# A change to a kernel

A Trainium2 kernel in Tile. Each change is traced through the code before it is run; then its result is given, and at the end why.

## The inputs

From the reference program:

~~~python
D_MODEL = 1024
BATCH = 1
SEQ = 256
DEPTH = 2
POOL_WINDOWS = (2, 4, 8, 16)
N_POOL_GROUPS = len(POOL_WINDOWS)
POOL_WIDTH = D_MODEL // 2
POOL_GROUP = POOL_WIDTH // N_POOL_GROUPS
RET_HEADS = 4
RET_QK_DIM = 64
RET_V_DIM = 128
RET_WIDTH = RET_HEADS * RET_V_DIM
RET_CHUNK = 128
ROPE_BASE = 10000.0
AB_SPLITS = (POOL_WIDTH,
             POOL_WIDTH + RET_HEADS * RET_QK_DIM,
             POOL_WIDTH + 2 * RET_HEADS * RET_QK_DIM,
             POOL_WIDTH + 2 * RET_HEADS * RET_QK_DIM + RET_WIDTH)
AB_IN = POOL_WIDTH + 2 * RET_HEADS * RET_QK_DIM + 2 * RET_WIDTH
AB_OUT_IN = POOL_WIDTH + RET_WIDTH
HGRN_HEADS = 8
HGRN_EXPAND = 128
HGRN_FDIM = HGRN_HEADS * HGRN_EXPAND
HGRN_V_DIM = D_MODEL // HGRN_HEADS
HGRN_CHUNK = 32
C_SPLITS = (HGRN_FDIM, 2 * HGRN_FDIM, 2 * HGRN_FDIM + D_MODEL)
C_IN = 2 * HGRN_FDIM + 2 * D_MODEL
PEER_HEADS = 8
PEER_NKEYS = 128
PEER_EXPERTS = PEER_NKEYS * PEER_NKEYS
PEER_KEY_DIM = 256
PEER_HALF = PEER_KEY_DIM // 2
def setup_inputs(seed=0):
    out = dict(first_inputs(seed))
    for name, value in second_inputs(seed + 1).items():
        if name != "x":
            out[name + "_2"] = value
    return out
def setup_inputs(seed=0):
    import zlib
    import numpy as np
    out = dict(_drawn_inputs(seed))
    spreads = {}
    factors = {'pool_scale': 3.306, 'ret_norm_g': 3.698, 'hgrn_norm_g': 4.118}
    for name, (base, spread) in spreads.items():
        noise = np.random.default_rng([zlib.crc32(name.encode()), seed]).standard_normal(out[name].shape)
        drawn = base * np.exp(spread * noise) if base else spread * noise
        out[name] = jnp.asarray(drawn.astype(out[name].dtype))
    for name, factor in factors.items():
        out[name] = (out[name] * factor).astype(out[name].dtype)
    return out
~~~

## The kernel

This version passes the check below. Parts that the changes do not touch are left out, as marked.

~~~python
import math
from contextlib import ExitStack, nullcontext
import numpy as np
import concourse.bass as bass
import concourse.tile as tile
from concourse import mybir
from concourse.masks import make_identity
from concourse._compat import with_exitstack
F32 = mybir.dt.float32
F32R = mybir.dt.float32r
F16 = mybir.dt.float16
U32 = mybir.dt.uint32
AF = mybir.ActivationFunctionType
ALU = mybir.AluOpType
AX = mybir.AxisListType.X
P = 128
T = 256
NT = 2
D = 1024
KT = D // P
META = 16
L = META + T
NCHUNK = 64
HEADS = 8
TOPK = 16
ALPHA = 4 ** 0.25
LN_EPS = 1e-5
EPS = 1e-6
LOWEST = -3.0e38
TG = 8
GSCALE = 1024.0
URGENT = 400
POOL_EVERY = 3
TAIL = 4
NEXT = 1
BG_TOP = 1250
BG_GATE = 1250
HALVES = slice(0, 512), slice(512, 1024)
class Kern:
    def __init__(self, ctx, tc, a):
        self.tc, self.nc, self.a = tc, tc.nc, a
        pool = lambda name, bufs, **kw: ctx.enter_context(tc.tile_pool(name=name, bufs=bufs, **kw))
        self.const = pool("const", 1)
        self.slots = pool("slots", 4)
        self.ring = pool("ring", 2)
        self.xt = pool("xt", 1)
        self.res = pool("res", 1)
        self.ohp = pool("ohp", 2)
        self.small = pool("small", 2)
        self.dram = pool("dram", 2, space=bass.MemoryType.DRAM)
        self.pacc = pool("pacc", 4, space=bass.MemoryType.PSUM)
        self.pmm = pool("pmm", 4, space=bass.MemoryType.PSUM)
        self.queue = []
        nc = self.nc
        self.ident = self.const.tile([P, P], F32, name="ident")
        make_identity(nc, self.ident)
        self.eps_ln = self.const.tile([P, 1], F32, name="eps_ln")
        nc.vector.memset(self.eps_ln, LN_EPS)
        self.eps_rms = self.const.tile([P, 1], F32, name="eps_rms")
        nc.vector.memset(self.eps_rms, EPS)
    def tables(self):
        nc = self.nc
        self.iota_exp = self.const.tile([P, P, TG], F16, name="iota_exp")
        self.iota16 = self.const.tile([P, TOPK], F32, name="iota16")
        nc.gpsimd.dma_start(out=self.iota16, in_=self.a["c_iota"][0:TOPK].partition_broadcast(P))
        ior = self.small.tile([P, P], F32, name="ior", bufs=1)
        nc.gpsimd.dma_start(out=ior, in_=self.a["c_iota"].partition_broadcast(P))
        nc.gpsimd.tensor_copy(self.iota_exp, ior.unsqueeze(2).to_broadcast([P, P, TG]))
    def mm(self):
        return self.pmm.tile([P, 512], F32, tag="mm", name="mm")
    def acc(self):
        return [self.pacc.tile([P, 512], F32, tag="acc", name="acc") for _ in range(2)]
    def slot(self):
        return Carve(self.slots.tile([P, 8192], F32, tag="slot", name="slot"))
    def xsplit_tiles(self):
        xh = self.xt.tile([P, KT, L], F32R, tag="xh", name="xh")
        xl = self.xt.tile([P, KT, L], F32R, tag="xl", name="xl")
        return xh, xl
    def tick(self):
        for g in list(self.queue):
            if next(g, self) is self:
                self.queue.remove(g)
    def drain(self):
        while self.queue:
            self.tick()
    def paced(self, work, budget):
        credit = 0.0
        while True:
            credit += budget
            with self.tc.issue_after(self.last.ins):
                while credit > 0:
                    c = next(work, self)
                    if c is self:
                        return
                    if not c:
# ... lines 96 to 98 left out
            yield
    def behind(self, ins):
        return self.tc.issue_after(ins.ins) if ins is not None else nullcontext()
    def later(self, work):
        while True:
            with self.behind(self.last), self.behind(self.last_hi), self.behind(self.last_load):
                if next(work, self) is self:
                    return
            yield
    def split(self, hi, lo, src, scale=None):
        nc = self.nc
        if scale is None:
            self.last_copy = nc.scalar.copy(hi, src)
            return nc.vector.tensor_sub(lo, src, hi)
        else:
            nc.scalar.activation(hi, src, AF.Copy, scale=scale)
            return nc.vector.scalar_tensor_tensor(lo, src, scale, hi.bitcast(F32), op0=ALU.mult, op1=ALU.subtract)
    def feed(self, plan):
        self.pool_every = 0
        def pieces():
            n = 0
            for dram, ends in plan:
                for c in range(dram.shape[0]):
                    r = self.ring.tile([P, 1024], F32, tag="raw", name="raw", bufs=4)
                    i = c - (dram.shape[0] - TAIL)
                    if ends and i >= 0:
                        if i == 0:
                            tail = self.slot().take([TAIL, 2, 1024]).bitcast(F32R)
                        hi, lo = tail[:, i, 0], tail[:, i, 1]
                    else:
                        hi = self.ring.tile([P, 1024], F32R, tag="hi", name="hi", bufs=3)
                        lo = self.ring.tile([P, 1024], F32R, tag="lo", name="lo", bufs=3)
                    self.last_load = self.nc.sync.dma_start(out=r, in_=dram[c])
                    n += 1
                    if self.pool_every and n % self.pool_every == 0:
                        self.nc.scalar.copy(hi, r)
                        self.nc.gpsimd.tensor_sub(lo, r, hi)
                    else:
                        self.last = self.split(hi, lo, r)
                        self.last_hi = self.last_copy
                    yield hi, lo
        self.pieces = pieces()
        self.ahead = []
    def look(self, n, after=None):
        with ExitStack() as st:
            if after is not None:
                st.enter_context(self.tc.issue_after(after.ins))
            while len(self.ahead) < n:
                self.ahead.append(next(self.pieces, None))
    def wsplit(self, k=None):
        self.look(3)
        t = self.ahead.pop(0)
        return t if k is None else tuple(x.rearrange("p (k n) -> p k n", k=k) for x in t)
    def to_dmajor(self, xh, xl, src, off, rows, scale_cols=None):
        nc = self.nc
        n = src.shape[-1] // P
        per = min(512 // rows, n)
        last = None
        for k0 in range(0, n, per):
            ps = self.mm()
            m = min(per, n - k0)
            for i in range(m):
                k = k0 + i
                nc.tensor.transpose(ps[:, i * rows:(i + 1) * rows], src[:, k * P:(k + 1) * P],
                                    self.ident[:rows, :rows])
            if scale_cols is None:
                v = ps[:, :m * rows].rearrange("p (k t) -> p k t", k=m)
                last = self.split(xh[:, k0:k0 + m, off:off + rows], xl[:, k0:k0 + m, off:off + rows], v)
            else:
                for i in range(m):
                    k = k0 + i
                    last = self.split(xh[:, k, off:off + rows], xl[:, k, off:off + rows],
                                      ps[:, i * rows:(i + 1) * rows], scale=scale_cols[:, k:k + 1])
        return last
    def mm3(self, out, lhs, rhs, first, last):
        (ah, al), (bh, bl) = lhs, rhs
        nc = self.nc
        nc.tensor.matmul(out, ah, bh, start=first, stop=False)
        nc.tensor.matmul(out, ah, bl, start=False, stop=False)
        return nc.tensor.matmul(out, al, bh, start=False, stop=last)
    def bcast_row(self, out, dram_row):
        self.nc.sync.dma_start(out=out, in_=dram_row.partition_broadcast(P))
    def rstd(self, out, var, eps, scale=1.0):
        nc = self.nc
        self.last_sqrt = nc.scalar.activation(out, var, AF.Sqrt, bias=eps[:out.shape[0]], scale=scale)
        nc.vector.reciprocal(out, out)
    def preload_sqrt(self):
        t = self.small.tile([P, 1], F32, name="warm")
        self.tc.keep_in_program_order(self.nc.scalar.activation(t, self.eps_ln, AF.Sqrt))
    def moments(self, src, rows=P):
        nc = self.nc
        st = self.small.tile([P, 2, 6], F32, name="st")
        for i in range(2):
            nc.vector.bn_stats(out=st[:rows, i], in_=src[:, i * 512:(i + 1) * 512])
        mv = self.small.tile([P, 2], F32, name="mv")
        nc.vector.bn_aggr(out=mv[:rows], in_=st[:rows].rearrange("p a b -> p (a b)"))
        return mv
    def scale_rows(self, y, src, tb, scale, row, op):
        nc = self.nc
        if tb:
            return nc.vector.scalar_tensor_tensor(y, src, scale, row, op0=ALU.mult, op1=op)
        nc.scalar.mul(y, src, scale)
        return nc.gpsimd.tensor_tensor(y, y, row, op=op)
    def turn(self, x, n, after):
        for tb in range(NT):
            with self.behind(after), self.behind(self.last_sqrt), self.behind(self.last_mm):
                for i, e in enumerate(HALVES):
                    last = self.to_dmajor(x[0][:, 4 * i:], x[1][:, 4 * i:], n[:, tb, e], META + tb * P, P)
        self.look(3, last)
        return last
    def layer_norm(self, h, pre, gb, x, then=None, n=None):
        nc = self.nc
        st = [self.small.tile([P, 2, 6], F32, name="st") for _ in range(NT)]
        def add(tb, i):
            hv = h[:, tb, HALVES[i]]
            nc.vector.scalar_tensor_tensor(hv, hv, ALPHA, pre[tb][i], op0=ALU.mult, op1=ALU.add)
            return nc.vector.bn_stats(out=st[tb][:, i], in_=hv)
        def scale(tb):
            mv = self.small.tile([P, 2], F32, name="mv")
            rs = self.small.tile([P, 1], F32, name="rs")
            nc.vector.bn_aggr(out=mv, in_=st[tb].rearrange("p a b -> p (a b)"))
            self.last_sqrt = nc.scalar.activation(rs, mv[:, 1:2], AF.Sqrt, bias=self.eps_ln)
            last = None
            for i, e in enumerate(HALVES):
                hv = h[:, tb, e]
                with self.behind(last if tb else None):
                    nc.vector.scalar_tensor_tensor(hv, hv, mv[:, 0:1], gb[:, 0, e], op0=ALU.subtract, op1=ALU.mult)
                if i == 0:
                    nc.vector.reciprocal(rs, rs)
                last = self.scale_rows(hv, hv, tb, rs, gb[:, 1, e], ALU.add)
            return last
        with self.tc.high_priority(URGENT):
            for i in range(2):
                add(0, i)
            scale(0)
            for i in range(2):
                first = add(1, i)
            if then:
                with self.behind(first):
                    then(0)
            last = scale(1)
            if then:
                last = then(1)
            return self.turn(x, h if n is None else n, last)
    def rms_norm(self, h, row, n, tb):
        nc = self.nc
        ss = self.small.tile([P, 2], F32, name="ss2")
        for i, e in enumerate(HALVES):
            nc.scalar.activation(n[:, tb, e], h[:, tb, e], AF.Square, accum_out=ss[:, i:i + 1])
        rs = self.small.tile([P, 1], F32, name="rs")
        nc.vector.tensor_add(rs, ss[:, 0:1], ss[:, 1:2])
        self.rstd(rs, rs, self.eps_rms, scale=1.0 / D)
        for e in HALVES:
            last = self.scale_rows(n[:, tb, e], h[:, tb, e], tb, rs, row[:, e], ALU.mult)
        return last
    def rms_scale(self, src, rows=P):
        nc = self.nc
        mv = self.moments(src, rows)
        rs = self.small.tile([P, 1], F32, name="rs")
        nc.vector.scalar_tensor_tensor(rs[:rows], mv[:rows, 0:1], mv[:rows, 0:1], mv[:rows, 1:2],
                                       op0=ALU.mult, op1=ALU.add)
        self.rstd(rs[:rows], rs[:rows], self.eps_rms)
        return rs
    def load_rows(self, w, *rows):
        t = w.take([len(rows), D])
        for i, r in enumerate(rows):
            self.bcast_row(t[:, i], r)
        return t
    def spill(self, h):
        d = self.dram.tile([P, NT, D], F32, tag="h", name="hd")
        self.nc.gpsimd.dma_start(out=d, in_=h)
        return d
    def reload(self, w, d):
        h = w.take([NT, D])
        self.nc.gpsimd.dma_start(out=h, in_=d)
        return h
    def opening(self, groups):
        n = [len(g[1]) for g in groups]
        at = [0] * len(groups)
        for part in range(3):
            for i, (out, terms) in enumerate(groups):
                for a, b, p in terms:
                    if p == part:
                        self.nc.tensor.matmul(out, a, b, start=at[i] == 0, stop=at[i] == n[i] - 1)
                        at[i] += 1
    def first_tok(self, xh, xl):
        ps = [self.mm()[:, :256] for _ in range(NT)]
        ws = [self.wsplit(4) for _ in range(2)]
        groups = []
        for tb in range(NT):
            t = slice(META + tb * P, META + (tb + 1) * P)
            terms = []
            for k in range(KT):
                hi, lo = (w[:, k % 4] for w in ws[k // 4])
                terms += [(xh[:, k, t], hi, 0), (xl[:, k, t], hi, 1), (xh[:, k, t], lo, 2)]
            groups.append((ps[tb], terms))
        self.opening(groups)
        self.tick()
        self.tick()
        return ps
    def first_dm(self, xh, xl, off):
        groups = []
        for _ in range(2):
            hi, lo = self.wsplit(KT)
            terms = []
            for k in range(KT):
                terms += [(hi[:, k], xh[:, k, off:], 0), (hi[:, k], xl[:, k, off:], 1), (lo[:, k], xh[:, k, off:], 2)]
            groups.append((self.mm()[:, :L - off], terms))
        self.opening(groups)
        self.tick()
        self.tick()
        return [g[0] for g in groups]
    def proj_tok(self, xh, xl):
        ps = [self.mm()[:, :256] for _ in range(NT)]
        for kk in range(0, KT, 4):
            hi, lo = self.wsplit(4)
            for tb in range(NT):
                t = slice(META + tb * P, META + (tb + 1) * P)
                for i in range(4):
                    k = kk + i
                    self.mm3(ps[tb], (xh[:, k, t], xl[:, k, t]), (hi[:, i], lo[:, i]), k == 0, k == KT - 1)
            self.tick()
        return ps
    def proj_dm(self, xh, xl, off):
        hi, lo = self.wsplit(KT)
        ps = self.mm()[:, :L - off]
        for k in range(KT):
            self.mm3(ps, (hi[:, k], lo[:, k]), (xh[:, k, off:], xl[:, k, off:]), k == 0, k == KT - 1)
        self.tick()
        return ps
    def out_rows(self, n, y, accs, after=lambda k: None):
        def row(yk, w, tb, m, k):
            t, e = slice(tb * P, (tb + 1) * P), slice(m * 512, (m + 1) * 512)
            return self.mm3(accs[tb][m], (yk[0][:, t], yk[1][:, t]), (w[0][:, e], w[1][:, e]), k == 0, k == n - 1)
        nxt = y(0)
        for k in range(n - TAIL):
            cur, nxt = nxt, y(k + 1)
            w = self.wsplit()
            for tb in range(NT):
                for m in range(2):
                    row(cur, w, tb, m, k)
            self.tick()
            after(k)
        ys = [nxt] + [y(k) for k in range(n - TAIL + 1, n)]
        self.look(TAIL + NEXT)
        ws = [self.ahead.pop(0) for _ in range(TAIL)]
        for tb in range(NT):
            for m in range(2):
                for i in range(TAIL):
                    self.last_mm = row(ys[i], ws[i], tb, m, n - TAIL + i)
    def peer(self, xh, xl, keys, late):
        nc = self.nc
        ks = self.slot()
        sc = self.slot()
        keysT = ks.take([HEADS, 2, P])
        nc.sync.dma_start(out=keysT, in_=keys)
        qsb = [ks.take([2, T]) for _ in range(2)]
        dec = ks.take([NT, 3, P])
        ku = ks.take([NT, 2, P]).bitcast(U32)
        it = ks.take([NT, HEADS * TOPK]).bitcast(F16).rearrange("p b (h i k) -> p b h i k", h=HEADS, i=2)
        eq = ks.take([NT, P * TOPK // 2]).bitcast(F16).rearrange("p b (s k) -> p b s k", k=TOPK)
        S = sc.take([HEADS, NT, 2, P])
        V = sc.take([NT, HEADS, 2, TOPK])
        I = sc.take([NT, HEADS, 2, TOPK]).bitcast(U32)
# ... lines 363 to 366 left out
        trs = self.res.tile([P, 4, T], F16, tag="trs", name="trs")
        def top16(vals, idx, src, wk):
            n = 340 if src.shape[-1] > P else 210
            nc.vector.max(out=vals[:, 0:8], in_=src)
            yield n
            nc.vector.max_index(out=idx[:, 0:8], in_max=vals[:, 0:8], in_values=src)
            yield n
            nc.vector.match_replace(out=wk, in_to_replace=vals[:, 0:8], in_values=src, imm_value=LOWEST)
            yield n
            nc.vector.max(out=vals[:, 8:16], in_=wk)
            yield n
            nc.vector.max_index(out=idx[:, 8:16], in_max=vals[:, 8:16], in_values=wk)
            yield n
        def abreast(gens):
            while gens:
                for g in list(gens):
                    c = next(g, self)
                    if c is self:
                        gens.remove(g)
                    else:
                        yield c
        def retrieve(h):
            yield from abreast([top16(V[:, tb, h, p], I[:, tb, h, p], S[:, h, tb, p], work[:, tb, p])
                                for tb in range(NT) for p in range(2)])
            for tb in range(NT):
                nc.vector.tensor_add(cand[:, tb], V[:, tb, h, 0].unsqueeze(2).to_broadcast([P, TOPK, TOPK]),
                                     V[:, tb, h, 1].unsqueeze(1).to_broadcast([P, TOPK, TOPK]))
                yield 340
            yield from abreast([top16(best[:, tb, h], pos[:, tb, h], cand[:, tb].rearrange("p a b -> p (a b)"),
                                      work[:, tb].rearrange("p a b -> p (a b)")) for tb in range(NT)])
        def finish(tb):
            f, kt, eqt, itt = dec[:, tb], ku[:, tb], eq[:, tb], it[:, tb]
            g = f[:, 2].rearrange("p (h k) -> p h k", h=HEADS)
            sm = self.small.tile([P, HEADS, 1], F32, tag="sm", name="sm")
            nc.vector.tensor_sub(g, best[:, tb], best[:, tb, :, 0:1].to_broadcast([P, HEADS, TOPK]))
            nc.scalar.activation(g, g, AF.Exp)
            pf = pos[:, tb].rearrange("p h k -> p (h k)")
            nc.vector.tensor_single_scalar(kt[:, 0], pf, 4, op=ALU.logical_shift_right)
            nc.vector.tensor_single_scalar(kt[:, 1], pf, TOPK - 1, op=ALU.bitwise_and)
            yield 600
            nc.vector.tensor_copy(f[:, 0:2], kt)
            nc.vector.tensor_copy(itt, I[:, tb])
            yield 500
            for p in range(2):
                e4 = eqt.rearrange("p (h s) k -> p h s k", h=HEADS)
                for i in range(2):
                    s = slice(i * 64, (i + 1) * 64)
                    nc.vector.tensor_tensor(eqt[:, s], f[:, p, s].unsqueeze(2).to_broadcast([P, 64, TOPK]),
                                            self.iota16.unsqueeze(1).to_broadcast([P, 64, TOPK]), op=ALU.is_equal)
                    yield 1150
                    hs = slice(i * 4, (i + 1) * 4)
                    nc.vector.tensor_tensor(e4[:, hs], e4[:, hs],
                                            itt[:, hs, p].unsqueeze(2).to_broadcast([P, 4, TOPK, TOPK]), op=ALU.mult)
                    yield 600
                    nc.vector.tensor_reduce(out=f[:, p, s].unsqueeze(2), in_=eqt[:, s], axis=AX, op=ALU.add)
                    yield 1150
            nc.vector.tensor_reduce(out=sm, in_=g, axis=AX, op=ALU.add)
            nc.vector.reciprocal(sm, sm)
            nc.vector.tensor_scalar_mul(sm, sm, GSCALE)
            nc.vector.tensor_mul(g, g, sm.to_broadcast([P, HEADS, TOPK]))
            yield 800
            yield 0
            ps = self.mm()
            for i in range(3):
                nc.tensor.transpose(ps[:, i * P:(i + 1) * P], f[:, i], self.ident)
            c = slice(tb * P, (tb + 1) * P)
            nc.scalar.copy(trs[:, 0:2, c], ps[:, :256].rearrange("p (i t) -> p i t", i=2))
            gt = ps[:, 256:384]
            nc.vector.tensor_copy(trs[:, 2, c], gt)
            nc.vector.tensor_sub(trs[:, 3, c], gt, trs[:, 2, c])
            yield 500
        ready = []
        def retrieval():
            for h in range(HEADS):
                while len(ready) <= h:
                    yield 0
                yield from retrieve(h)
            yield from abreast([finish(0), finish(1)])
        def similar(h, q):
            qs = qsb[h % 2]
            for i in range(2):
                nc.scalar.copy(qs[:, i], q[i])
            yield
            s = self.mm().rearrange("p (t i n) -> p t i n", t=NT, i=2)
            for tb in range(NT):
                for p in range(2):
                    nc.tensor.matmul(s[:, tb, p], qs[:, p, tb * P:(tb + 1) * P], keysT[:, h, p], start=True, stop=True)
            nc.scalar.copy(S[:, h], s)
            ready.append(h)
        def product():
            ps = self.mm().rearrange("p (i t) -> p i t", i=2)
            for i in range(2):
                hi, lo = self.wsplit(KT)
                for k in range(KT):
                    self.mm3(ps[:, i], (hi[:, k], lo[:, k]), (xh[:, k, META:], xl[:, k, META:]), k == 0, k == KT - 1)
                self.tick()
            return ps
        self.queue.append(self.paced(retrieval(), BG_TOP))
        for h in range(HEADS):
            if h == 0:
                q = self.first_dm(xh, xl, META)
            else:
                q = product()
                q = [q[:, 0], q[:, 1]]
            self.queue.append(similar(h, q))
        act = [None] * 4
        half = NCHUNK // 2
        def scores(c):
            q, j = divmod(2 * c, 32)
            if j == 0:
                act[q] = self.slot().take([32, T])
            ps = product()
            nc.scalar.activation(act[q][:, j:j + 2], ps, AF.Gelu)
        def onehots(hf, tg):
            ts = slice(tg * TG, (tg + 1) * TG)
            oh2 = self.ohp.tile([P, P, TG], F16, tag="oh2", name="oh2")
            gs = [self.ohp.tile([P, 64, TG], F16, tag=f"g{i}", name="g") for i in range(2)]
# ... lines 484 to 492 left out
        def apply(hf, ts, oh2, gs):
            G = self.mm().rearrange("p (t j) -> p t j", t=TG)
            for t in range(TG):
                for i in range(2):
                    nc.tensor.matmul(G[:, t], oh2[:, :, t], gs[i][:, :, t], start=i == 0, stop=i == 1)
            for q in range(2):
                v = act[2 * hf + q][:, :, ts].rearrange("p j t -> p t j")
                nc.vector.scalar_tensor_tensor(v, G[:, :, q * 32:(q + 1) * 32], 1.0 / GSCALE, v,
                                               op0=ALU.mult, op1=ALU.mult)
        def gates(hf):
            last = None
            for tg in range(T // TG + 1):
                cur = onehots(hf, tg) if tg < T // TG else None
                yield 1700
                if last:
                    apply(hf, *last)
                    yield 700
                last = cur
        def coef(e):
            q, j = divmod(e, 32)
            ch = self.ring.tile([P, T], F32R, tag="ch", name="ch", bufs=4)
            cl = self.ring.tile([P, T], F32R, tag="cl", name="cl", bufs=4)
            self.split(ch, cl, act[q][:, j])
            return ch, cl
        for c in range(half):
            scores(c)
        self.drain()
        self.queue.append(self.paced(gates(0), BG_GATE))
        for c in range(half, NCHUNK):
            scores(c)
        self.drain()
        self.queue.append(self.paced(gates(1), BG_GATE))
        accs = [self.acc() for _ in range(NT)]
        def after(e):
            if e == NCHUNK - 3:
                self.drain()
            if e == 40:
                self.queue.append(self.later(late(accs)))
            if e == 2 * NCHUNK - 8:
                self.preload_sqrt()
        self.out_rows(2 * NCHUNK, coef, accs, after)
        return accs
    def mixer_ab(self, xh, xl):
        nc, a = self.nc, self.a
        A, B, Y = self.slot(), self.slot(), self.slot()
# ... lines 538 to 554 left out
        def rotate(dst, ps, tb):
            hv = lambda t: t.rearrange("p (h e i) -> p h e i", h=4, e=2)
            t = tmp[:, tb]
            for e in range(2):
                nc.vector.tensor_mul(hv(t)[:, :, e], hv(ps)[:, :, 1 - e],
                                     rot[:, 1, tb, e * 32:(e + 1) * 32].unsqueeze(1).to_broadcast([P, 4, 32]))
            d = dst.rearrange("p (h i) -> p h i", h=4)
            nc.vector.tensor_mul(d, ps.rearrange("p (h i) -> p h i", h=4),
                                 rot[:, 0, tb].unsqueeze(1).to_broadcast([P, 4, 64]))
            nc.vector.tensor_add(dst, dst, t)
        def retention():
            for i in range(2):
                while len(done) <= i:
                    yield
                yield
                for hp in range(2):
                    pt = self.mm()[:64].rearrange("p (h t) -> p h t", h=2)
                    for h in range(2):
                        for tb in range(NT):
# ... lines 574 to 577 left out
            for h in range(4):
                ps = self.mm()
                nc.tensor.matmul(ps[:, :T], qT[:64, 1, h, :P], qT[:64, 0, h], start=True, stop=True)
                nc.tensor.matmul(ps[:, T:384], qT[:64, 1, h, P:], qT[:64, 0, h, P:], start=True, stop=True)
                nc.vector.tensor_mul(sc[:, h, :T], ps[:, :T], dec[:, h])
                nc.vector.tensor_mul(sc[:, h, T:], ps[:, T:384], dec[:, h, :P])
                if h == 1:
                    yield
            while len(done) < 4:
                yield
            yield
            oa = self.acc()
            for tb in range(NT):
                o = oa[tb]
                for h in range(4):
                    e = slice(h * P, (h + 1) * P)
                    if tb == 0:
                        nc.tensor.matmul(o[:, e], sc[:, h, :P], v[:, 0, e], start=True, stop=True)
                    else:
                        nc.tensor.matmul(o[:, e], sc[:, h, P:T], v[:, 0, e], start=True, stop=False)
                        nc.tensor.matmul(o[:, e], sc[:, h, T:], v[:, 1, e], start=False, stop=True)
                yield
                st = self.small.tile([P, 4, 6], F32, name="hst")
                mv = self.small.tile([P, 4, 2], F32, name="hmv")
                rs = self.small.tile([P, 4, 1], F32, name="hrs")
                for h in range(4):
                    nc.vector.bn_stats(out=st[:, h], in_=o[:, h * P:(h + 1) * P])
                for h in range(4):
                    nc.vector.bn_aggr(out=mv[:, h], in_=st[:, h])
# ... lines 607 to 645 left out
        for tb in range(NT):
            nc.vector.tensor_mul(yb[:, tb], yb[:, tb], sg[:, tb])
        def after(k):
            if k == 0:
                for tb in range(NT):
                    self.to_dmajor(yt[:, 0, 4:], yt[:, 1, 4:], yb[:, tb], tb * P, P, scale_cols=col[:, 4:])
                self.preload_sqrt()
        self.out_rows(KT, lambda k: (yt[:, 0, k], yt[:, 1, k]), accs, after)
        return accs
    def lower_bounds(self, lo_b):
        nc = self.nc
        c = self.small.tile([P, 4, KT], F32, name="lbc", bufs=1)
# ... lines 658 to 674 left out
        d = self.dram.tile([2, D], F32, tag="lb", name="lb")
# ... lines 676 to 678 left out
    def mixer_c(self, xh, xl, lo_b, w):
        nc, a = self.nc, self.a
        A, C, S = self.slot(), self.slot(), self.slot()
# ... lines 682 to 690 left out
        st = S.take([HEADS, 7, P])
# ... lines 692 to 702 left out
        stt = self.small.tile([P, NT, HEADS, 6], F32, name="cst", bufs=1)
        mv = self.small.tile([P, NT, HEADS, 2], F32, name="cmv", bufs=1)
        ss = self.small.tile([P, NT, HEADS, 1], F32, name="css", bufs=1)
# ... lines 706 to 778 left out
        def state_lane(odd):
            for hd in range(odd, HEADS, 2):
                while got["i"] <= hd // 2 or got.get("k", 0) <= 2 * (hd // 4) + 1:
                    yield
                yield from states(hd)
                yield
                got["s", odd] = hd + 1
        def attend_lane(odd):
            for hd in range(odd, HEADS, 2):
                while got["q"] <= hd or got.get(("s", hd % 2), 0) <= hd or got.get("k", 0) <= hd // 2:
                    yield
                yield from attend(hd)
# ... lines 791 to 822 left out
        def y(hd):
            e = slice(hd * P, (hd + 1) * P)
            ps = self.mm()[:, :T]
            for tb in range(NT):
                nc.vector.scalar_tensor_tensor(sg[:, tb, e], os[tb][hd // 4][:, hd % 4 * P:(hd % 4 + 1) * P], ss[:, tb, hd], sg[:, tb, e],
                                               op0=ALU.mult, op1=ALU.mult)
                nc.tensor.transpose(ps[:, tb * P:(tb + 1) * P], sg[:, tb, e], self.ident)
            self.split(yh[:, hd, META:], yl[:, hd, META:], ps, scale=col[:, hd:hd + 1])
# ... lines 831 to 835 left out
    def mixer_ssd(self, xh, xl):
        nc, a = self.nc, self.a
        H, G, W = 24, 4, 384
        A, B, C, E = self.slot(), self.slot(), self.slot(), self.slot()
# ... lines 840 to 860 left out
        row = E.take([3, H])
# ... lines 862 to 869 left out
        wdt2 = [self.ring.tile([P, T], F32R, tag=t, name=t, bufs=4)[:, :KT * H].rearrange("p (k n) -> p k n", k=KT)
# ... lines 871 to 933 left out
        def heads(t):
            return t.rearrange("p (h i) -> p h i", i=64)
        def per_head(t, n):
            return t.unsqueeze(2).to_broadcast([t.shape[0], n, 64])
        def turn(m, x):
            yield
            pt = self.mm()
            for tb in range(NT):
                nc.tensor.transpose(pt[:, tb * P:(tb + 1) * P], x[:, sl[1 + tb]], self.ident)
            nc.tensor.transpose(pt[:META, T:T + P], x[:, :META], self.ident)
            ptv = pt[:, :T].rearrange("p (b c) -> p b c", b=NT)
            if m < 4:
                e = slice(m * P, (m + 1) * P)
                nc.scalar.copy(Bt[:, 1:, e], ptv)
                nc.scalar.copy(Bt[:META, 0, e], pt[:META, T:T + P])
            else:
                e = slice((m - 8) * P, (m - 7) * P)
                nc.scalar.copy(xs[:, :, e], ptv)
                nc.scalar.copy(xsm[:META, e], pt[:META, T:T + P])
                got["x"] += 1
        def prepare(g):
# ... lines 955 to 958 left out
            for tb in range(NT):
                nc.gpsimd.tensor_mul(heads(y[:, tb, e]), heads(xs[:, tb, e]), per_head(row[:, 2, hs], 6))
            yield
            for tb in range(NT):
                nc.vector.tensor_mul(heads(xdt[:, tb, e]), heads(xs[:, tb, e]), per_head(dtm[:, 1 + tb, hs], 6))
            ps = self.mm()[:, :W]
            nc.tensor.matmul(ps, Bt[:META, 0, n], xsm[:META, e], start=True, stop=True)
            nc.scalar.copy(S0[:, e], ps)
            ps = self.mm()[:, :W]
            nc.tensor.matmul(ps, Bt[:, 1, n], xd0[:, e], start=True, stop=True)
            yield
# ... lines 970 to 973 left out
        def unit(g, tb):
# ... lines 975 to 978 left out
            nc.tensor.matmul(cb, Bd[:, g, tl], Cd[:, g, tl], start=True, stop=True)
            nc.tensor.matmul(po, Cd[:, g, tl], (S1 if tb else S0)[:, e], start=True, stop=True)
            for i in range(6):
                nc.vector.tensor_scalar_mul(am[:, tb, i], gt, av[:, 1 + tb, g * 6 + i][:, None])
            yield
            nc.vector.tensor_mul(cbm[:, tb], cb, le)
            for q in range(2):
                sg = self.mm()[:, :W].rearrange("p (i l) -> p i l", i=3)
                for i in range(3):
                    nc.tensor.matmul(sg[:, i], am[:, tb, q * 3 + i], le, start=True, stop=True)
# ... lines 989 to 1002 left out
        def prepare_lane():
            for g in range(G):
                while got["x"] < 3 * (g + 1) or not got["dt"]:
                    yield
                yield from prepare(g)
        def lane(tb):
            for g in range(G):
                while got["s"] <= g:
                    yield
                yield from unit(g, tb)
                got[f"u{tb}"] = g + 1
        rs = self.small.tile([P, NT, G, 1], F32, name="grs", bufs=1)
        mv = self.small.tile([P, NT, G, 2], F32, name="gmv", bufs=1)
        st = self.small.tile([P, NT, G, 6], F32, name="gst", bufs=1)
        def close_lane():
            for g in range(G):
# ... lines 1019 to 1021 left out
                for tb in range(NT):
                    nc.vector.tensor_mul(y[:, tb, e], y[:, tb, e], sz[:, tb, e])
                    nc.vector.bn_stats(out=st[:, tb, g], in_=y[:, tb, e])
                for tb in range(NT):
                    nc.vector.bn_aggr(out=mv[:, tb, g], in_=st[:, tb, g])
                r, m0, m1 = rs[:, :, g], mv[:, :, g, 0:1], mv[:, :, g, 1:2]
                nc.vector.tensor_mul(r, m0, m0)
# ... lines 1029 to 1033 left out
                yield
        self.queue += [self.later(steps()), prepare_lane(), lane(0), lane(1), close_lane()]
        self.pool_every = POOL_EVERY
        first = self.first_dm(xh, xl, 0)
        for m in range(20):
            if m == 17:
                self.pool_every = 0
            ps = self.proj_dm(xh, xl, 0) if m > 1 else first[m]
            cv = cvr[m % 2]
            nc.scalar.activation(cv, ps, AF.Identity, scale=cw[:, m, 3:4], bias=cw[:, m, 4:5])
            for j in range(1, 4):
                nc.vector.scalar_tensor_tensor(cv[:, j:], ps[:, :L - j], cw[:, m, 3 - j:4 - j], cv[:, j:],
                                               op0=ALU.mult, op1=ALU.add)
            x = Cd[:, m - 4] if 4 <= m < 8 else Bd[:, m] if m < 4 else xst[m % 2]
            nc.scalar.activation(x, cv, AF.Silu)
            if m < 4 or m >= 8:
                self.queue.insert(0, turn(m, x))
        for j in range(4):
            nc.scalar.copy(scx[:, j], self.proj_dm(xh, xl, 0))
# ... lines 1053 to 1071 left out
        for tb in range(NT):
            self.to_dmajor(yh, yl, y[:, tb, :D], META + tb * P, P, scale_cols=col)
        self.drain()
        yt = self.slot().take([2, KT, T]).bitcast(F32R)
        def after(k):
            if k == 0:
                for tb in range(NT):
                    self.to_dmajor(yt[:, 0], yt[:, 1], y[:, tb, D:], tb * P, P, scale_cols=col[:, 8:])
                for j in range(4):
                    self.split(yt[:, 0, 4 + j], yt[:, 1, 4 + j], scx[:, j, META:])
                self.preload_sqrt()
        self.out_rows(2 * KT, lambda k: (yh[:, k, META:], yl[:, k, META:]) if k < KT else (yt[:, 0, k - KT], yt[:, 1, k - KT]),
                      accs, after)
        return accs
class Carve:
    def __init__(self, t):
        self.t, self.at = t, 0
    def take(self, shape):
        n = math.prod(shape)
        assert self.at + n <= 8192, (self.at, n)
        v = self.t[:, self.at:self.at + n]
        self.at += n
        if len(shape) == 1:
            return v
        names = "abcd"[:len(shape)]
        pat = f"p ({' '.join(names)}) -> p {' '.join(names)}"
        return v.rearrange(pat, **dict(zip(names, shape)))
def cols_k(w):
    n = w.shape[1] // P
    return np.ascontiguousarray(w.reshape(KT, P, n, P).transpose(2, 1, 0, 3)).reshape(n, P, D)
def halves_k(w):
    n = w.shape[1] // 256
    return np.ascontiguousarray(w.reshape(2, 4, P, n, 256).transpose(3, 0, 2, 1, 4)).reshape(2 * n, P, D)
def rows_k(w):
    return np.ascontiguousarray(w).reshape(-1, P, D)
def keys_t(k):
    return np.ascontiguousarray(k.transpose(3, 0, 1, 2))
def shape_constants():
# ... lines 1110 to 1112 left out
    inv = f32(1.0) / (f32(10000.0) ** np.linspace(0.0, 1.0, 32, dtype=f32))
    ang = t.astype(f32)[:, None] * inv[None, :].astype(f32)
    cos, sin = np.cos(ang).astype(f32), np.sin(ang).astype(f32)
    rot = np.stack([np.concatenate([cos, cos], 1), np.concatenate([-sin, sin], 1)])
    lg = np.log1p(-np.exp2(-5.0 - np.arange(4.0)))
    diff = t[None, :] - i[:, None]
    dec = np.where(diff[:, None] >= 0, 0.125 * np.exp(lg[None, :, None] * np.maximum(diff[:, None], 0)), 0.0)
    band = []
    for w in (2, 4, 8, 16):
        s, u = t[:, None], t[None, :]
        m = np.where((u >= s) & (u - s < w), 1.0 / np.minimum(u + 1, w), 0.0) - (u == s)
        band.append(np.concatenate([m[:P], m[P:, P:]], axis=1))
    same = i[:, None] // 32 == i[None, :] // 32
    le, gt = i[:, None] <= i[None, :], i[:, None] > i[None, :]
    return {
        "c_iota": i.astype(f32),
# ... lines 1129 to 1132 left out
        "c_bgt": (same & gt).astype(f32),
        "c_cm": (i[:, None] // 32 == np.arange(4)[None, :]).astype(f32),
        "c_tri": np.stack([le, gt], axis=1).astype(f32),
    }
def columns(x):
    return np.ascontiguousarray(x.reshape(-1, P).T)
def layouts(i):
# ... lines 1140 to 1143 left out
    w = i["w_in_2"][0]
    z, xbc, dt, sc = np.split(w, [1536, 4096, 4120], axis=1)
    scb, scc, scx = np.split(sc, 3, axis=1)
    cw, cb = i["conv_ssd_w_2"][0], i["conv_ssd_b_2"][0]
    order = cat([np.arange(1536, 2560), np.arange(1536)])
    cw = cat([cw, cb[None]])[:, order]
    out = dict(shape_constants())
    out.update(
# ... lines 1152 to 1175 left out
    tabs = [(i["peer_w_q"][l], i["peer_sub_keys"][l], i["peer_u"][l], i["peer_v"][l]) for l in range(2)]
    tabs.append((i["w_q_2"][0], i["sub_keys_2"][0], i["expert_u_2"][0], i["expert_v_2"][0]))
    for l, (wq, keys, u, v) in enumerate(tabs):
        out[f"wq{l}"], out[f"keys{l}"] = cols_k(wq), keys_t(keys)
        out[f"ut{l}"], out[f"vt{l}"] = cols_k(u.T), rows_k(v)
    return out
PLAN = ("ab_in ab_out wq0 ut0 vt0 c_fi c_q c_g c_out wq1 ut1 vt1 ssd_in ssd_z ssd_out wq2 ut2 vt2").split()
ENDS = ("ab_out", "vt0", "c_out", "vt1", "ssd_out", "vt2")
@with_exitstack
def build(ctx, tc, a, out):
    nc = tc.nc
    K = Kern(ctx, tc, a)
    w = K.slot()
    h = w.take([NT, D])
    for tb in range(NT):
# ... lines 1191 to 1193 left out
    x = K.xsplit_tiles()
    K.to_dmajor(*x, h[:, 0], META, P)
    K.feed([(a[n], n in ENDS) for n in PLAN])
    with K.behind(K.last_copy):
        K.look(2)
    K.to_dmajor(*x, h[:, 1], META + P, P)
    K.tables()
    gb = w.take([2, D])
    def rows():
        for _ in range(10):
            yield
        for i, n in enumerate(("ln_g", "ln_b")):
            K.bcast_row(gb[:, i], a[n][0, 0])
    K.queue.append(K.later(rows()))
    pre = K.mixer_ab(*x)
    x = K.xsplit_tiles()
    K.layer_norm(h, pre, gb, x)
    hd = K.spill(h)
    kept = {}
    def before_c(accs):
        w = kept["w"] = K.slot()
        kept["gb"] = K.load_rows(w, a["ln_g"][0, 1], a["ln_b"][0, 1])
        kept["lb"] = w.take([2, D])
        kept["h"] = K.reload(w, hd)
        yield from K.lower_bounds(kept["lb"])
    pre = K.peer(*x, a["keys0"], before_c)
    w, h = kept["w"], kept["h"]
    x = K.xsplit_tiles()
    K.layer_norm(h, pre, kept["gb"], x)
    pre = K.mixer_c(*x, kept["lb"], w)
    gb = kept["gb"]
    for i, n in enumerate(("ln_g", "ln_b")):
        K.bcast_row(gb[:, i], a[n][1, 0])
    x = K.xsplit_tiles()
    K.layer_norm(h, pre, gb, x)
    hd = K.spill(h)
    def before_ssd(accs):
        w = kept["w"] = K.slot()
        kept["gb"] = K.load_rows(w, a["ln_g"][1, 1], a["ln_b"][1, 1])
        row = kept["row"] = K.load_rows(w, a["g_mix_2"][0])
        mt = kept["n"] = w.take([NT, D])
        mt = mt[:, 0]
        mT = kept["mT"] = w.take([KT, META])
        nc.scalar.dma_start(out=mt[:META], in_=a["meta"])
        kept["h"] = K.reload(w, hd)
        yield
        yield
        rs = K.rms_scale(mt[:META], META)
        nc.vector.scalar_tensor_tensor(mt[:META], mt[:META], rs[:META], row[:META, 0], op0=ALU.mult, op1=ALU.mult)
        yield
        ps = K.mm()
        for k in range(KT):
            nc.tensor.transpose(ps[:, k * META:(k + 1) * META], mt[:META, k * P:(k + 1) * P], K.ident[:META, :META])
        nc.scalar.copy(mT, ps[:, :KT * META].rearrange("p (k t) -> p k t", k=KT))
    pre = K.peer(*x, a["keys1"], before_ssd)
    h = kept["h"]
    x = K.xsplit_tiles()
    n = kept["n"]
    last = K.layer_norm(h, pre, kept["gb"], x, then=lambda tb: K.rms_norm(h, kept["row"][:, 0], n, tb), n=n)
    with K.behind(last), K.behind(K.last_copy):
        K.split(x[0][:, :, :META], x[1][:, :, :META], kept["mT"])
    hd = K.spill(h)
    pre = K.mixer_ssd(*x)
    w = K.slot()
    row = K.load_rows(w, a["g_ffn_2"][0])
    h = K.reload(w, hd)
    n = w.take([NT, D])
    x = K.xsplit_tiles()
    with tc.high_priority(URGENT):
        for tb in range(NT):
            for i, e in enumerate(HALVES):
                nc.vector.tensor_add(h[:, tb, e], h[:, tb, e], pre[tb][i])
            last = K.rms_norm(h, row[:, 0], n, tb)
        K.turn(x, n, last)
    hd = K.spill(h)
    def before_end(accs):
        w = kept["w"] = K.slot()
        kept["row"] = K.load_rows(w, a["g_final_2"])
        kept["h"] = K.reload(w, hd)
        yield
    pre = K.peer(*x, a["keys2"], before_end)
    h, row = kept["h"], kept["row"]
    n = kept["w"].take([NT, D])
    for tb in range(NT):
        for i, e in enumerate(HALVES):
            nc.vector.tensor_add(h[:, tb, e], h[:, tb, e], pre[tb][i])
        K.rms_norm(h, row[:, 0], n, tb)
        for e in HALVES:
            nc.sync.dma_start(out=out[tb * P:(tb + 1) * P, e], in_=n[:, tb, e])
def kernel(**inputs):
    import concourse.bacc as bacc
    from concourse.bass_utils import run_bass_kernel_spmd
    nc = bacc.Bacc("TRN2", target_bir_lowering=False, num_devices=1)
    arrays = layouts(inputs)
    a = {k: nc.dram_tensor(k, v.shape, mybir.dt.from_np(v.dtype), kind="ExternalInput").ap()
         for k, v in arrays.items()}
    out = nc.dram_tensor("out", (T, D), F32, kind="ExternalOutput").ap()
    with tile.TileContext(nc) as tc:
        build(tc, a, out)
    r = run_bass_kernel_spmd(nc, [arrays], core_ids=[0])
    return np.asarray(r.results[0]["out"]).reshape(1, T, D)
~~~

## The check

Each version is built for the chip and then run in the instruction-level simulator with its race detector on. The run must end, and the outputs must be finite and agree with the reference within bounds. A version can fail by a data race, a semaphore race, a deadlock, NaN or inf, wrong values, a read of memory that it has not written, or a refusal by the build. The simulator fills memory that was never written with NaN and refuses most reads of bytes that still belong to an earlier tile. Tile gives a tile its slot at its first write; tiles of one tag take their slots in the order in which the code first writes them, while other ready work may be reordered; a deadlock over slots is found when the kernel is built.

## Change 1, to the kernel above

~~~diff
--- before.py
+++ after.py
@@ -32,7 +32,7 @@
 URGENT = 400
 POOL_EVERY = 3
 TAIL = 4
-NEXT = 1
+NEXT = 2
 BG_TOP = 1250
 BG_GATE = 1250
 HALVES = slice(0, 512), slice(512, 1024)
@@ -50,7 +50,7 @@
         self.dram = pool("dram", 2, space=bass.MemoryType.DRAM)
         self.pacc = pool("pacc", 4, space=bass.MemoryType.PSUM)
         self.pmm = pool("pmm", 4, space=bass.MemoryType.PSUM)
-        self.queue = []
+        self.queue, self.pending = [], []
         nc = self.nc
         self.ident = self.const.tile([P, P], F32, name="ident")
         make_identity(nc, self.ident)
@@ -199,14 +199,22 @@
             return nc.vector.scalar_tensor_tensor(y, src, scale, row, op0=ALU.mult, op1=op)
         nc.scalar.mul(y, src, scale)
         return nc.gpsimd.tensor_tensor(y, y, row, op=op)
-    def turn(self, x, n, after):
-        for tb in range(NT):
-            with self.behind(after), self.behind(self.last_sqrt), self.behind(self.last_mm):
-                for i, e in enumerate(HALVES):
-                    last = self.to_dmajor(x[0][:, 4 * i:], x[1][:, 4 * i:], n[:, tb, e], META + tb * P, P)
-        self.look(3, last)
-        return last
-    def layer_norm(self, h, pre, gb, x, then=None, n=None):
+    def turn(self, x, n, after, then=lambda: None):
+        def half(tb, i):
+            with self.tc.high_priority(URGENT), ExitStack() as st:
+                for ins in (after, self.last_sqrt, self.last_mm):
+                    st.enter_context(self.behind(ins))
+                return self.to_dmajor(x[0][:, 4 * i:], x[1][:, 4 * i:], n[:, tb, HALVES[i]], META + tb * P, P)
+        def begin():
+            last = half(1, 0)
+            with self.behind(last), self.behind(self.last_copy):
+                then()
+        def finish():
+            self.look(1, half(1, 1))
+        half(0, 0)
+        half(0, 1)
+        self.pending = [begin, finish]
+    def layer_norm(self, h, pre, gb, x, then=None, n=None, end=lambda: None):
         nc = self.nc
         st = [self.small.tile([P, 2, 6], F32, name="st") for _ in range(NT)]
         def add(tb, i):
@@ -239,7 +247,7 @@
             last = scale(1)
             if then:
                 last = then(1)
-            return self.turn(x, h if n is None else n, last)
+            self.turn(x, h if n is None else n, last, end)
     def rms_norm(self, h, row, n, tb):
         nc = self.nc
         ss = self.small.tile([P, 2], F32, name="ss2")
@@ -272,42 +280,52 @@
         h = w.take([NT, D])
         self.nc.gpsimd.dma_start(out=h, in_=d)
         return h
-    def opening(self, groups):
-        n = [len(g[1]) for g in groups]
-        at = [0] * len(groups)
-        for part in range(3):
-            for i, (out, terms) in enumerate(groups):
-                for a, b, p in terms:
-                    if p == part:
-                        self.nc.tensor.matmul(out, a, b, start=at[i] == 0, stop=at[i] == n[i] - 1)
-                        at[i] += 1
+    def take(self, n):
+        self.look(n)
+        return [self.ahead.pop(0) for _ in range(n)]
     def first_tok(self, xh, xl):
         ps = [self.mm()[:, :256] for _ in range(NT)]
-        ws = [self.wsplit(4) for _ in range(2)]
-        groups = []
-        for tb in range(NT):
+        ws = [tuple(t.rearrange("p (k n) -> p k n", k=4) for t in w) for w in self.take(2)]
+        def part(tb, i, ks=range(KT)):
             t = slice(META + tb * P, META + (tb + 1) * P)
-            terms = []
-            for k in range(KT):
-                hi, lo = (w[:, k % 4] for w in ws[k // 4])
-                terms += [(xh[:, k, t], hi, 0), (xl[:, k, t], hi, 1), (xh[:, k, t], lo, 2)]
-            groups.append((ps[tb], terms))
-        self.opening(groups)
+            for k in ks:
+                self.nc.tensor.matmul(ps[tb], (xh, xl, xh)[i][:, k, t], ws[k // 4][i // 2][:, k % 4],
+                                      start=i == 0 and k == 0, stop=i == 2 and k == KT - 1)
+        with self.tc.high_priority(URGENT):
+            part(0, 0)
+            self.step()
+            part(1, 0, range(4))
+            self.step()
+            part(1, 0, range(4, KT))
+        for i in (1, 2):
+            for tb in range(NT):
+                part(tb, i)
         self.tick()
         self.tick()
         return ps
     def first_dm(self, xh, xl, off):
-        groups = []
-        for _ in range(2):
-            hi, lo = self.wsplit(KT)
-            terms = []
-            for k in range(KT):
-                terms += [(hi[:, k], xh[:, k, off:], 0), (hi[:, k], xl[:, k, off:], 1), (lo[:, k], xh[:, k, off:], 2)]
-            groups.append((self.mm()[:, :L - off], terms))
-        self.opening(groups)
+        ps = [self.mm()[:, :L - off] for _ in range(2)]
+        ws = [tuple(t.rearrange("p (k n) -> p k n", k=KT) for t in w) for w in self.take(2)]
+        def part(j, i, ks=range(KT)):
+            for k in ks:
+                self.nc.tensor.matmul(ps[j], ws[j][i // 2][:, k], (xh, xl, xh)[i][:, k, off:],
+                                      start=i == 0 and k == 0, stop=i == 2 and k == KT - 1)
+        with self.tc.high_priority(URGENT):
+            self.step()
+            part(0, 0, range(4))
+            self.step()
+            part(1, 0, range(4))
+            for j in range(2):
+                part(j, 0, range(4, KT))
+        for i in (1, 2):
+            for j in range(2):
+                part(j, i)
         self.tick()
         self.tick()
-        return [g[0] for g in groups]
+        return ps
+    def step(self):
+        if self.pending:
+            self.pending.pop(0)()
     def proj_tok(self, xh, xl):
         ps = [self.mm()[:, :256] for _ in range(NT)]
         for kk in range(0, KT, 4):
@@ -1249,9 +1267,8 @@
     h = kept["h"]
     x = K.xsplit_tiles()
     n = kept["n"]
-    last = K.layer_norm(h, pre, kept["gb"], x, then=lambda tb: K.rms_norm(h, kept["row"][:, 0], n, tb), n=n)
-    with K.behind(last), K.behind(K.last_copy):
-        K.split(x[0][:, :, :META], x[1][:, :, :META], kept["mT"])
+    K.layer_norm(h, pre, kept["gb"], x, then=lambda tb: K.rms_norm(h, kept["row"][:, 0], n, tb), n=n,
+                 end=lambda: K.split(x[0][:, :, :META], x[1][:, :, :META], kept["mT"]))
     hd = K.spill(h)
     pre = K.mixer_ssd(*x)
     w = K.slot()
~~~

### Trace

1. The hunks in order.
 - `NEXT` goes 1 to 2, so `out_rows` calls `look(6)` (tags raw, hi, lo).
 - `self.pending` is a new list.
 - `turn` emits token block 0 at once and leaves block 1 in two closures, `begin` and `finish` (tag mm, tiles xh/xl, source h or n).
 - `layer_norm` gains `end` and returns nothing.
 - `opening` goes; `take(n)` comes; `first_tok` and `first_dm` are rewritten with `step()` calls between matmul groups (PSUM tag mm).
 - `build` passes the META split as `end`.

2. Weight ring. Near the end of any `out_rows`, `wsplit` does `look(3)` and pops one, leaving two tail pieces in `ahead`. `look(6)` then fetches tail pieces 2 and 3, which live in the `tail` slot, and two pieces of the next weight in hi/lo (`bufs=3`). Four pops leave exactly two. `first_*` calls `take(2)`: `look(2)` fetches nothing and both are popped. `finish` runs `look(1, ...)` with `ahead` empty, so one piece enters the third hi/lo buffer. Two held plus one new is three of three, and the last hi of the non-tail rows was read by matmuls that depend on none of these. `raw` has 4. For `vt2` the fetch appends two `None`s and nobody pops them. The first use, in `mixer_ab`, is fed by `K.look(2)` in `build`. The ring fits.

3. Arithmetic of `first_tok`. Old terms were (xh,hi), (xl,hi), (xh,lo). New: `(xh, xl, xh)[i]` with `ws[k // 4][i // 2]`, so i=0 gives hi, i=1 hi, i=2 lo. k=0 takes `ws[0][0][:, 0]`, k=5 `ws[1][0][:, 1]`, k=7 at i=2 `ws[1][1][:, 3]` with stop. Start appears once per `ps[tb]`; `range(4, KT)` has none, so k=4 accumulates. `first_dm` likewise: `part(j, 0, range(4))` starts at k=0, `range(4, KT)` continues, i=2 with k=7 stops. The products are the same.

4. Does an interleaved transpose or second group clear another group's written bits? The Trainium skill's PSUM page says a starting matmul clears the whole 2 KiB bank in its quadrants. Each `mm()` tile is [P,512] F32 = 2048 bytes, one full bank, so ps[0], ps[1] and the transposes sit in separate banks. Not a fault.

5. Order of x writes and reads. `half(0,0)` and `half(0,1)` write columns META..META+127 of k 0-3 and 4-7. In `first_tok`, `part(0, 0)` reads only block 0. `begin` writes block 1, k 0-3, and `part(1, 0, range(4))` reads those; `finish` writes k 4-7 before `range(4, KT)`. In `first_dm`, `begin` precedes `range(4)` for both j, and `finish` precedes `range(4, KT)`. xl is read only at i=1, after both. With `off=0` (ssd) the META columns are read too: `end` runs inside `begin`, covering all k before the first `part`. Every read follows its write in program order, so Tile sees the dependency.

6. Could something read x while work is pending? In `peer`, only `keysT`, takes and generator definitions come before the first `first_dm`; the queued `paced` retrieval runs only on `tick`, which comes after the parts. In `mixer_ssd` the generators are queued before `first_dm` and `tick` is also later. `lane`, `turn(m, x)` and `steps` are therefore not run earlier. The preambles of `mixer_c` and `mixer_ssd` are partly left out; whether they read xh cannot be seen. `mixer_c` must call `first_tok` or `first_dm` for `pending` to empty; its call is in an unseen line.

7. PSUM slots. The first-write order in `first_tok` is half(0,0), half(0,1), ps0, half(1,0), ps1, half(1,1): six tiles over four mm slots. Each half needs one tile (n=4, per=4) and frees it after its split. The fifth takes half(0,0)'s slot, the sixth half(0,1)'s; neither waits on a later tile. In `first_dm` the order is half(1,0), ps0, half(1,1), ps1; again each wait is for a split that needs no later bank.

8. Lifetimes of deferred sources. h or n is now read inside the next mixer. `peer` after `mixer_ab`: w(h), ks and sc occupy three slots, act[0] a fourth, act[1] needs w, whose last reads (`half(1,1)` and the spill) are far earlier. In `mixer_c`, w is kept anyway: 6144 of 8192 words are visible, and A, C, S make four.

9. The tight place is `mixer_ssd`: A, B, C, E are four slots while kept["w"] holds h, n and mT (2048+1024+2048+128+2048 = 7296 words). mT and n are now read by `begin` and `finish`, which stand after the preamble in the code. Can the fourth of those tiles, if first written in the preamble, wait for w while w's release waits for that tile? w's release needs the spill, the four transposes per half, the splits and the META split. Those need n, ident, mm banks and ordering behind `after`, `last_sqrt`, `last_mm` and `last_copy`. `after` and `last_mm` belong to instructions already emitted; `last_copy` is reset by the half's own `split`. None touches E in the printed lines. The matmul parts between the two steps need only weights already in `ahead` and xh. Other ready work may be reordered, so a blocked E write need not block them. `last_sqrt` would matter if the unseen preamble called `rstd` on data in the fourth slot; no printed line does so.

10. New ordering edges. `finish` queues the third piece's Vector subtract behind half(1,1)'s subtract; under `pool_every` the subtract may go to GpSimd, from SBUF only, and the edge simply does not apply. Each edge points to an earlier instruction, so the ordering edges by themselves form no cycle. The removed `look(3, last)` only prefetched; no data ordering leaves with it.

11. Names and legality. `Kern.take` does not clash with `Carve.take`. `half` in `peer` is a local in another scope. `self.step` handles the empty list in the first `mixer_ab`. `layer_norm`'s former return value was used only at the changed call. In `end`, mT in SBUF is read by Scalar and Vector as previously. For the last `turn` in `build`, `then` defaults to a no-op and returns nothing needed.

12. Weighing. Arithmetic, rings, banks and read order close on printed lines. The riskiest new access is the late read of n and mT in `mixer_ssd` under slot pressure; `self.step()` as the first act of `first_dm`, with sources independent of the new slots, closes it as far as the lines show. The forecast is a pass, with a slot deadlock as the residual.

Verdict before the run: it passes the check (chance of passing: 77 in 100).

### Result

The version passed the check.

## Why change 1 passed

A near version read memory that it had not written, or went out of bounds:

~~~text
RuntimeError: Attempt to read data for sbuf tensor xh_21480 (id: 2781) accessed memory that's partially uninitialized
~~~

From that version to this one:

~~~diff
--- before.py
+++ after.py
@@ -206,12 +206,13 @@
                     st.enter_context(self.behind(ins))
                 return self.to_dmajor(x[0][:, 4 * i:], x[1][:, 4 * i:], n[:, tb, HALVES[i]], META + tb * P, P)
-        def finish():
-            last = half(1, 1)
+        def begin():
+            last = half(1, 0)
             with self.behind(last), self.behind(self.last_copy):
                 then()
-            self.look(1, last)
+        def finish():
+            self.look(1, half(1, 1))
         half(0, 0)
         half(0, 1)
-        self.pending = [lambda: half(1, 0), finish]
+        self.pending = [begin, finish]
     def layer_norm(self, h, pre, gb, x, then=None, n=None, end=lambda: None):
         nc = self.nc
~~~

The fragile place is the META columns of `xh` in `mixer_ssd`. `first_dm(xh, xl, 0)` reads `(xh, xl, xh)[i][:, k, off:]` with `off` 0, so even the first group, `part(0, 0, range(4))`, reads columns 0 to 15. The transposes write only from `META + tb * P`; columns 0 to 15 come solely from the `end` split of `kept["mT"]`. In this version `begin` runs `half(1, 0)` and then `then()`, and the first `self.step()` precedes that group. The split covers all eight k, so the META columns of k 4 to 7 are written too.

In the near version the first step was only `lambda: half(1, 0)`, with `then()` in `finish`, the second step. The matmuls of k 0 to 3 for j = 0 were thus written before the META split, and Tile had no earlier write to wait for. That fits the message, a partially uninitialized `xh`. It does not name the reading instruction, but the diff does nothing else of weight than move `then()` ahead of that group, and with this the fault is gone. The `peer` calls pass `off` = `META` and skip those columns.

The rule comes from the code and the check: dependencies follow program order, so a deferred write must stand before its first reader.

The trace in hindsight. The forecast was right. Step 5 decided it: "`end` runs inside `begin`, covering all k before the first `part`". That is the line the near version lacked, though step 12 ranked the late reads of n and mT above it.

The recounts hold: six pieces looked up, four popped, two left; 7296 words in `kept["w"]`; six mm tiles over four slots.

The result settles step 9's open slot deadlock: the version built and ran to its end in the simulator. Steps 6 and 9 rested partly on left-out preamble lines of `mixer_c` and `mixer_ssd`. Chip behaviour: not run.

To carry over. When a change defers writes of an operand into closures run between matmul groups, list for each group the columns it reads, at each offset a caller passes, and check that the closure writing them runs before it.
